# A change to a kernel

A Trainium2 kernel in raw Bass. Each change is traced through the code before it is run; then its result is given, and at the end why.

## The inputs

From the reference program:

~~~python
D_MODEL = 1024
BATCH = 1
SEQ = 256
DEPTH = 2
DEC_BATCH = 8
DEC_SEQ = 4
PAST_LEN = 2048
PAGE_SIZE = 128
A_WIDTH = D_MODEL
A_GROUPS = 8
A_GROUP_DIM = A_WIDTH // A_GROUPS
A_CHUNK = 128
R_HEADS = 4
R_QK_DIM = D_MODEL // R_HEADS
R_V_DIM = 2 * R_QK_DIM
R_QK_WIDTH = R_HEADS * R_QK_DIM
R_V_WIDTH = R_HEADS * R_V_DIM
R_CHUNK = 128
ROPE_BASE = 10000.0
IN_COLS = 2 * A_WIDTH + 2 * R_QK_WIDTH + 2 * R_V_WIDTH + 2 * D_MODEL
N_GROUPS = 4
EXPERTS_PER_GROUP = 8
N_EXPERTS = N_GROUPS * EXPERTS_PER_GROUP
TOP_K = 2
EXPERT_DIM = 256
EPS = 1e-6
kernel_name = "hybrid_gmlp_retention_hmoe_decode_step"
_drawn_inputs = setup_inputs
def setup_inputs(seed: int = 0) -> dict:
    key = jax.random.key(seed)
    ks = jax.random.split(key, 24)
    nrm = jax.random.normal
    D = D_MODEL
    f32 = jnp.float32
    return {
        "x_prompt": nrm(ks[0], (BATCH, SEQ, D), f32),
        "x_sample": nrm(ks[1], (DEC_BATCH, DEC_SEQ, D), f32),
        "state_ret": 0.05 * nrm(ks[2], (DEPTH, DEC_BATCH, R_HEADS, R_QK_DIM, R_V_DIM), f32),
        "c_prompt": nrm(ks[3], (BATCH, D), f32),
        "c_sample": nrm(ks[4], (DEC_BATCH, D), f32),
        "w_mod": 0.5 * D ** -0.5 * nrm(ks[5], (DEPTH, D, 6 * D), f32),
        "b_mod": 0.02 * nrm(ks[6], (DEPTH, 6 * D), f32),
        "norm1_g": 1.0 + 0.02 * nrm(ks[7], (DEPTH, D), f32),
        "w_in": D ** -0.5 * nrm(ks[8], (DEPTH, D, IN_COLS), f32),
        "ln_v_g": 1.0 + 0.02 * nrm(ks[9], (DEPTH, A_WIDTH), f32),
        "ln_v_b": 0.02 * nrm(ks[10], (DEPTH, A_WIDTH), f32),
        "w_s": A_CHUNK ** -0.5 * nrm(ks[11], (DEPTH, A_GROUPS, A_CHUNK, A_CHUNK), f32),
        "b_s": 1.0 + 0.02 * nrm(ks[12], (DEPTH, A_GROUPS, A_CHUNK), f32),
        "w_a_out": A_WIDTH ** -0.5 * nrm(ks[13], (DEPTH, A_WIDTH, D), f32),
        "w_b_out": R_V_WIDTH ** -0.5 * nrm(ks[14], (DEPTH, R_V_WIDTH, D), f32),
        "w_o": D ** -0.5 * nrm(ks[15], (DEPTH, D, D), f32),
        "norm2_g": 1.0 + 0.02 * nrm(ks[16], (DEPTH, D), f32),
        "w_router_group": D ** -0.5 * nrm(ks[17], (DEPTH, D, N_GROUPS), f32),
        "b_router_group": 0.01 * nrm(ks[18], (DEPTH, N_GROUPS), f32),
        "w_router_expert": D ** -0.5 * nrm(ks[19], (DEPTH, D, N_EXPERTS), f32),
        "b_router_expert": 0.01 * nrm(ks[20], (DEPTH, N_EXPERTS), f32),
        "w_gate": D ** -0.5 * nrm(ks[21], (DEPTH, N_EXPERTS, D, EXPERT_DIM), f32),
        "w_up": D ** -0.5 * nrm(ks[22], (DEPTH, N_EXPERTS, D, EXPERT_DIM), f32),
        "w_down": EXPERT_DIM ** -0.5 * nrm(ks[23], (DEPTH, N_EXPERTS, EXPERT_DIM, D), f32),
        "final_g": 1.0 + 0.02 * nrm(jax.random.fold_in(key, 99), (D,), f32),
    }
def setup_inputs(seed=0):
    import zlib
    import numpy as np
    out = dict(_drawn_inputs(seed))
    spreads = {}
    factors = {'ln_v_g': 2.761,
     'ln_v_b': 2.86,
     'b_s': 7.474,
     'norm2_g': 3.329,
     'b_router_group': 8.0,
     'b_router_expert': 6.963,
     'final_g': 2.856}
    for name, (base, spread) in spreads.items():
        noise = np.random.default_rng([zlib.crc32(name.encode()), seed]).standard_normal(out[name].shape)
        drawn = base * np.exp(spread * noise) if base else spread * noise
        out[name] = __import__('jax').numpy.asarray(drawn.astype(out[name].dtype))
    for name, factor in factors.items():
        out[name] = (out[name] * factor).astype(out[name].dtype)
    return out
~~~

## The kernel

This version passes the check below. Parts that the changes do not touch are left out, as marked.

~~~python
import math
from contextlib import ExitStack
import numpy as np
import concourse.bass as bass
from concourse import mybir
D = 1024
SEQ = 256
DEPTH = 2
NB, NT = 8, 4
NS = NB * NT
TOK = SEQ + NS
PAST = 2048
P = 128
KT = D // P
HEADS, DK, DV = 4, 256, 512
QKW, VW = HEADS * DK, HEADS * DV
GROUPS, PER_GROUP, FE = 4, 8, 256
NE = GROUPS * PER_GROUP
# ... lines 19 to 24 left out
PACK = 2 * TOK
HEAD = TOK + CAP
TAIL = PACK - HEAD
HGW = PACK + OCAP
# ... lines 29 to 31 left out
SLOT_STEPS = (
    [("mod", i) for i in range(MODS)] + [(kind, i) for kind in ("v", "u", "ga", "a", "q", "k") for i in range(2)]
    + [("vr", i) for i in range(4)] + [("gr", i) for i in range(4)] + [("st", i) for i in range(NB)]
    + [("gb", 0), ("gb", 1)] + [("b", i) for i in range(4)] + [("o", 0), ("o", 1)]
# ... lines 36 to 41 left out
def layer_steps(l):
    early = [("mod", (0, i)) for i in range(4)] + [("fold", "start"), ("scale", 1), ("affine", 1)] if l == 0 else [("affine", 1)]
    begin = [("rstd", 1)] + early
# ... lines 45 to 50 left out
    columns = [(kind, i) for kind in ("q", "k") for i in range(2)] + [("vr", i) for i in range(4)]
    spread = []
    for n, step in enumerate(columns):
        spread += [step] + late[n:n + 1]
        if n == min(len(late), len(columns) - 1):
            spread += [("fold", "token"), ("scale", 2)]
# ... lines 57 to 64 stand in the diff
    ahead = [("mod", (1, i)) for i in range(4)] if l == 0 else [("mod", (1, 10)), ("mod", (1, 11)), ("busy", 8), ("busy", 6)]
    group = ("fold", "next" if l == 0 else "gate")
    route = (
        [("ssq", 2), ("o", 0), ("o", 1), ahead[0], ("rstd", 2), ahead[1], ("busy", 6), ("affine", 2), ("logits", 0), ("htok", 0)]
        + [ahead[2]] + ([("busy", 3)] if l == 0 else []) + [("place", 0), ahead[3], ("gather", 0), ("offsets", 0), group]
# ... lines 70 to 83 left out
def tiles_of(step, l):
    kind, i = step
    if kind in ("v", "vr", "gr"):
        return ["p0", "p1", "s"]
    if kind in ("u", "ga", "a", "q", "k", "gb", "o"):
        return ["c0", "c1", "c2", "c3"]
    if kind == "mod":
        return ["modp"]
    if kind == "b":
        return ["c0", "c1"]
# ... lines 94 to 109 stand in the diff
    return ["t"]
TILES, used = {}, [0] * 8
def use(key, b):
    TILES[key] = (b, used[b])
    used[b] += 1
# ... lines 115 to 121 left out
for _l in range(DEPTH):
    if _l == 0:
        use((0, "ss1"), YBANK)
    for _s in STEPS[_l]:
        if _s[0] == "ssq":
            use((_l, "ss2"), YBANK)
        if _s == ("st", 0):
# ... lines 129 to 132 left out
        if _s[0] == "mod" or _s[0] == "fold" and waiting is not None and FOLD_OF[waiting[1][1]][0:2] == (_l, _s[1]):
            use_fold(YBANK if _s in (("fold", "next"), ("fold", "gate")) else None)
# ... lines 135 to 150 left out
for _l in range(DEPTH):
    for _s in STEPS[_l]:
        kind, i = _s
# ... lines 154 to 156 left out
        elif _s in SLOT_OF:
            LOADS.append((_l, _s))
            if kind != "st":
                LAST_TILE[_l, _s] = (_l, _s, tiles_of(_s, _l)[-1])
    for _p in range(PAIRS):
        for _q in range(3):
            LOADS.append((_l, ("pair", _p, _q)))
            LAST_TILE[_l, ("pair", _p, _q)] = (_l, ("pair", _p), "gu" if _q < 2 else "y1")
# ... lines 165 to 173 left out
for _key in LOADS:
    if _key[1][0] == "st":
# ... lines 176 to 179 left out
    l, step = key
# ... lines 181 to 183 left out
    if step[0] == "pair":
        return l * LAYER_SLOTS + TOKEN_SLOTS + 3 * step[1] + step[2]
    return l * LAYER_SLOTS + SLOT_OF[step]
CONSTS = {}
_at = 0
# ... lines 189 to 196 stand in the diff
    CONSTS[_name] = (_at, _width)
    _at += _width
CW = _at
CFIRST = P + ROWS + 1
PFIRST = 6 * KT + 2 * KT
PARAMS = {}
_at = 0
for _name, _width in [
    ("bmod", 6 * KT), ("g1", KT), ("g2", KT), ("lng", D), ("lnb", D), ("lngs", 2 * P), ("lnbs", 2 * P),
    ("bs", 8 * P), ("wst", 8 * P), ("bss", 8 * NS), ("wss", 2 * NS), ("wr", KT * 36), ("br", 1),
# ... lines 207 to 209 left out
PW = _at
def decay(head):
    return math.log1p(-(2.0 ** (-5 - head)))
def constants():
    f = np.float32
    c = np.zeros((P, CW), f)
    def put(name, value):
        at, width = CONSTS[name]
        c[:, at:at + width] = np.asarray(value, f).reshape(P, width)
    p = np.arange(P)
    put("ident", np.eye(P))
    put("modfold", (p[:, None] % NS == np.arange(ROWS)[None, :]))
    put("tri", p[:, None] < p[None, :])
    put("tri_copies", p[:, None] < p[None, :] % NS)
    put("tri_incl", p[:, None] <= p[None, :])
    put("fold", (p[:, None] % NS == p[None, :] % NS) * 0.25)
    half = DK // 2
    inv_freq = np.power(f(10000.0), -np.arange(half, dtype=f) / f(half)).astype(f)
    pos = np.concatenate([np.arange(SEQ), np.tile(PAST + np.arange(NT), NB)]).astype(f)
    angle = (inv_freq[:, None] * pos[None, :]).astype(f)
    put("cos", np.cos(angle))
    put("sin", np.sin(angle))
    g = np.array([decay(h) for h in range(HEADS)])
# ... lines 233 to 240 stand in the diff
    h, b, s = p // NS, p % NS // NT, p % NT
    same = (h[:, None] == h[None, :]) & (b[:, None] == b[None, :]) & (s[None, :] >= s[:, None])
# ... lines 243 to 248 stand in the diff
    put("iota8", np.broadcast_to(np.arange(8) - 64, (P, 8)))
    e = np.arange(NE)
    put("iota32", np.broadcast_to(e - 576, (P, NE)))
    put("base32", np.broadcast_to(e * CAP, (P, NE)))
    put("slotcol", p)
    put("eps", np.full(P, EPS))
    put("half", np.full(P, -0.5))
    put("novr", np.broadcast_to(np.arange(NOVER), (P, NOVER)))
    put("gurow", np.broadcast_to(TOKEN_SLOTS + e // 2 * 3 + e % 2, (P, NE)))
    put("drow", np.broadcast_to(TOKEN_SLOTS + e // 2 * 3 + 2, (P, NE)))
    put("dhalf", np.broadcast_to(e % 2, (P, NE)))
    return c
QK_AT = 0
MERGED_AT = QK_AT + 2 * KT * TOK
VV_AT = MERGED_AT + KT * TOK
SG_AT = VV_AT + 2 * VW + DV
WORK = SG_AT + 2 * VW + DV
TURNS = 6
SUM_BANKS = (6, 7, 2, 3, 4, 5)
VARS = 3 + 2 * HEADS + 1
LN_DONE = 3
B_DONE = 2 * HEADS + 1
NORMS = 2 * DEPTH
SAMPLES = slice(SEQ, TOK)
TTILES = ((0, P), (1, P), (2, NS))
def build(nc, stream, consts, params, x_in, c_in, gfin, y_out, state_out, state_sample_out, v_out):
    f32, i32 = mybir.dt.float32, mybir.dt.int32
    ALU, ACT, AX = mybir.AluOpType, mybir.ActivationFunctionType, mybir.AxisListType
    with ExitStack() as ctx:
        def sb(name, shape, dt=f32):
            return ctx.enter_context(nc.sbuf_tensor(name, shape, dt))
        def sem(name):
            return ctx.enter_context(nc.semaphore(name))
        ring = [sb(f"ring{r}", [P, SLOT]) for r in range(RING)]
        cst = sb("cst", [P, CW])
        prm = sb("prm", [P, PW])
        xT = sb("xT", [P, KT, TOK])
        hT = sb("hT", [P, KT, TOK])
        cT = sb("cT", [P, KT, 32])
        mods = sb("mods", [P, DEPTH, 6 * KT, ROWS])
        bias_next = sb("bias_next", [P, 6 * KT])
        scaled = sb("scaled", [P, KT, ROWS])
        modp = sb("modp", [P, 2, 512])
        ones = sb("ones", [P, P])
        spare = sb("spare", [P, 1])
        work = sb("work", [P, WORK])
        rope = sb("rope", [P, 2, TOK])
        stats = sb("stats", [P, 2, 6])
# ... lines 297 to 304 stand in the diff
        novf = sb("novf", [1, 2])
        novi = sb("novi", [1, 2], i32)
        otab = sb("otab", [1, 4, NOVER], i32)
        offi = sb("offi", [1, NE], i32)
        gfs = sb("gfs", [P, KT])
        ovd = sb("ovd", [P, KT * TOK])
        slotcol = sb("slotcol_now", [P, 1])
        ps = [ctx.enter_context(nc.psum_tensor(f"ps{b}", [P, 512], f32)) for b in range(8)]
        def C(name):
            at, width = CONSTS[name]
            return cst[:, at:at + width]
        def R(name):
            at, width = PARAMS[name]
            return prm[:, at:at + width]
        def cut(ap, *shape):
            if len(shape) == 1:
                return ap
            names = "abc"[:len(shape)]
            return ap.rearrange(f"p ({' '.join(names)}) -> p {' '.join(names)}", **dict(zip(names, shape)))
        def W(at, *shape):
            return cut(work[:, at:at + int(np.prod(shape))], *shape)
        qT = W(QK_AT, KT, TOK)
        kT = W(QK_AT + KT * TOK, KT, TOK)
        bT = W(QK_AT, 2 * KT, TOK)
        merged = W(MERGED_AT, KT, TOK)
        vn = W(VV_AT, 2, D)
        vns = W(VV_AT + 2 * D, 2, P)
        uT = W(VV_AT + 2 * D + 2 * P, KT, TOK)
        vr = W(VV_AT, 2, VW)
        vrs = W(VV_AT + 2 * VW, DV)
        sgb = cut(ovd[:, :], KT, TOK)
        sg = W(SG_AT, 2, VW)
        sgs = W(SG_AT + 2 * VW, DV)
        mixed = W(SG_AT, 512)
# ... lines 339 to 345 stand in the diff
            place[0] += int(np.prod(shape))
            return W(at, *shape)
        xs = [W(0, KT, P)]
        ovw = work[:, KT * P:KT * P + SLOT]
        psel = X(3, PACK)
        htok = X(3, D)
# ... lines 352 to 360 left out
        yslot = X(D)
        first_xs = cut(yslot, KT, P)
        part = X(TOK)
        diag = cut(prm[:, bs_at:bs_at + 3 * 4 * P], 3 * 4, P)
        over_hid = cut(ovd[:, 2 * D:2 * D + 4 * 64], 4, 64)
# ... lines 366 to 394 left out
        var_ready = sem("var_ready")
        rstd_ready = sem("rstd_ready")
        ln_ready = sem("ln_ready")
        fold_ready = sem("fold_ready")
        v_stored = sem("v_stored")
# ... lines 400 to 406 stand in the diff
        x_ready = sem("x_ready")
        exp_in = sem("exp_in")
        exp_out = sem("exp_out")
        counts_ready = sem("counts_ready")
        offsets_ready = sem("offsets_ready")
# ... lines 412 to 428 left out
        def wait_reads(eng, keys, free=None):
            least = {}
            for key in keys:
                b, u = TILES[key]
                least[b] = max(least.get(b, 0), u + 1)
            if free is not None:
                b, u = TILES[free]
                least[b] = max(least.get(b, 0), u)
            for b, value in least.items():
                if value > 0:
                    eng.wait_ge(acc_free[b], value)
        def wait_free(pe, key, reads=()):
            wait_reads(pe, reads, free=key)
            return ps[bank(key)]
        def wait_made(eng, key):
            b, u = TILES[key]
            eng.wait_ge(acc_ready[b], u + 1)
            return ps[b]
        def made(ins, key):
            ins.then_inc(acc_ready[bank(key)], 1)
        def taken(ins, key):
            ins.then_inc(acc_free[bank(key)], 1)
# ... lines 451 to 454 left out
        def tiles(l, step, names):
            return [(l, step, name) for name in names]
        def mod_of(l):
            return mods[:, l, :, :]
        def row(ap, index):
            return ap[bass.ds(index, 1), :, :].rearrange("o p w -> (o p) w")
        block = ctx.enter_context(nc.Block())
        @block.sync
        def _(sp):
            def load(n):
                sp.dma_start(ring[n % RING][:, :], row(stream, row_of(LOADS[n]))).then_inc(slot_loaded[n % RING], 16)
            def load_half(n, half):
                cols = slice(half * SLOT // 2, (half + 1) * SLOT // 2)
                landed = rest_of_slot if half else slot_loaded
                sp.dma_start(ring[n % RING][:, cols], row(stream, row_of(LOADS[n]))[:, cols]).then_inc(landed[n % RING], 16)
            sp.dma_start(cT[:, :, :], c_in).then_inc(c_loaded, 16)
            sp.dma_start(xT[:, :, :], x_in).then_inc(x_loaded, 16)
            sp.dma_start(prm[:, 0:PFIRST], params[0, :, 0:PFIRST]).then_inc(head_loaded, 16)
# ... lines 473 to 476 left out
            for n in range(RING, len(LOADS)):
                if n == RING + 1:
                    sp.dma_start(cst[:, CFIRST:CW], consts[:, CFIRST:CW]).then_inc(rest_loaded, 16)
                    sp.dma_start(gfs[:, :], gfin).then_inc(rest_loaded, 16)
                    sp.dma_start(prm[:, PFIRST:PW], params[0, :, PFIRST:PW]).then_inc(params_loaded[0], 16)
# ... lines 482 to 499 left out
            sp.wait_ge(rf_stored, 16 * HEADS * DEPTH)
        @block.gpsimd
        def _(pool):
# ... lines 503 to 505 left out
            def inverse_root(l, n):
# ... lines 507 to 512 left out
                pool.tensor_tensor(rstd[:, m:m + 1], rstd[:, m:m + 1], C("half"), ALU.pow).then_inc(rstd_ready, 1)
            for l in range(DEPTH):
                if l > 0:
                    pool.wait_ge(x_ready, (norm_of(l, 1) - 1) * KT + 1)
                    pool.dma_start(prm[:, PFIRST:PW], params[l, :, PFIRST:PW]).then_inc(params_loaded[l], 16)
                pool.wait_ge(params_loaded[l], 16)
                wss = cut(R("wss"), 2, NS)
                mask = C("mixmask").rearrange("p (o t) -> p o t", o=1).broadcast_to([P, 2, NS])
                pool.tensor_tensor(wss, wss, mask, ALU.mult).then_inc(mask_ready, 1)
# ... lines 522 to 525 left out
                for step in STEPS[l]:
# ... lines 527 to 531 left out
                    elif step == ("lnfold", 1):
# ... lines 533 to 535 left out
                        pool.dma_start(row(v_out, l), work[:, VV_AT + 2 * D:VV_AT + 2 * D + 2 * P]).then_inc(v_stored, 16)
                        pool.memset(prm[:, ln_at:ln_at + 2 * D], 0.0).then_inc(qm_zero, 1)
                    elif kind == "st":
                        if i == 0:
                            wait_reads(pool, [(l, ("kts", 0), "t")])
                        for b in range(2) if i == 0 else range(i + 1, min(i + 2, NB)):
                            if b >= 2:
                                wait_made(pool, (l, ("st", b - 2), f"1{HEADS - 1}"))
                            pool.tensor_tensor(kzm[:, b % 2, :], kzs[:, :], C("zetas")[:, b:b + 1].broadcast_to([P, DK]), ALU.mult).then_inc(kzm_ready, 1)
# ... lines 545 to 561 left out
                if l + 1 < DEPTH:
                    pool.dma_start(prm[:, 0:PFIRST], params[l + 1, :, 0:PFIRST]).then_inc(head_next, 16)
                first = pool.value_load(novi[0:1, 0:1], min_val=0, max_val=DEPTH * NOVER)
                number = pool.value_load(novi[0:1, 1:2], min_val=0, max_val=NOVER)
                with pool.If(number > 0):
                    wait_made(pool, (l, ("pair", 0), f"g{KT // 2 - 1}"))
                    with pool.Fori(0, number) as n:
# ... lines 569 to 574 left out
                        pool.dma_start(ovw, row(stream, l * LAYER_SLOTS + gu)).then_inc(over_gu_loaded, 16)
                        pool.wait_ge(over_down_made, o + 1)
                        pool.dma_start(ovd[:, 0:2 * D], halves[bass.ds(l * LAYER_SLOTS + dn, 1), bass.ds(half, 1), :, :].rearrange("s q p w -> (s q p) w")).then_inc(over_down_loaded, 16)
# ... lines 578 to 582 left out
        def _(pe):
            pending = []
            def mm(out, lhsT, rhs, start, stop, **k):
                return nc.tensor.matmul(out, lhsT, rhs, start=start, stop=stop, **k)
# ... lines 587 to 647 left out
            def gather(keys, four, cols, at):
                for k in range(4 * four, 4 * four + 4):
                    out = wait_free(pe, keys[k % 4]) if at == 0 else ps[bank(keys[k % 4])]
# ... lines 651 to 666 left out
            for l in range(DEPTH):
                for step in STEPS[l]:
# ... lines 669 to 704 left out
                    elif kind == "mix":
# ... lines 706 to 713 left out
                        made(last, (l, step, "t"))
                    elif kind == "mixs":
                        pe.wait_ge(ln_ready, l * LN_DONE + 3)
                        out = wait_free(pe, (l, step, "t"))
                        for s in range(2):
                            last = mm(out[:, s * NS:s * NS + NS], vns[32 * i:32 * i + 32, s, :],
                                      R("wss")[32 * i:32 * i + 32, s * NS:s * NS + NS], True, True)
                        made(last, (l, step, "t"))
                    elif kind == "kts":
                        out = wait_free(pe, (l, step, "t"), [(l, (m, s), f"c{c}") for m in "qk" for s in range(2) for c in range(4)])
                        for dt in range(2):
                            for h in range(HEADS):
                                last = mm(out[32 * h:32 * h + 32, dt * P:dt * P + P], kT[:, 2 * h + dt, SAMPLES], C("ident"),
                                          True, True, skip_group_check=True)
                        made(last, (l, step, "t"))
                    elif kind == "scs":
                        out = wait_free(pe, (l, step, "t"))
                        for dt in range(2):
                            for h in range(HEADS):
                                last = mm(out[32 * h:32 * h + 32, 0:NS], kT[:, 2 * h + dt, SAMPLES], qT[:, 2 * h + dt, SAMPLES],
                                          dt == 0, dt == 1, skip_group_check=True)
                        made(last, (l, step, "t"))
                    elif kind == "kt":
                        out = wait_free(pe, (l, step, "t"))
                        for c in range(2):
                            for dt in range(2):
                                last = transposed(out[:, (2 * c + dt) * P:(2 * c + dt) * P + P], kT[:, 2 * i + dt, c * P:c * P + P], C("ident"))
                        made(last, (l, step, "t"))
                    elif kind == "sc":
# ... lines 743 to 771 stand in the diff
                            wait_free(pe, (l, "ysample"), [(l, ("scs", 0), "t")] + [(l, ("vr", m), "s") for m in range(4)])
                            mm(out[:, :], scs[:, :], vrs, True, False, skip_group_check=True)
                            pe.wait_ge(qm_ready, l + 1)
                        state = cut(slot(l, step)[:, :], HEADS, 2, DV)
                        def outer(dt):
                            for h in range(HEADS):
                                wait_free(pe, (l, step, f"{dt}{h}"))
                            for h in range(HEADS):
                                key = (l, step, f"{dt}{h}")
                                made(mm(ps[bank(key)][:, :], kzm[32 * h:32 * h + 32, i % 2, dt * P:dt * P + P],
                                        vrs[32 * h:32 * h + 32, :], True, True), key)
                        for dt in range(2):
                            for h in range(HEADS):
                                last = mm(out[32 * h:32 * h + 32, :], qm[:, i, 2 * h + dt, :], state[:, h, dt, :],
                                          False, i == NB - 1 and dt == 1, skip_group_check=True)
                            if i == NB - 1 and dt == 1:
                                made(last, (l, "ysample"))
                            if dt == 0:
                                pe.wait_ge(kzm_ready, l * NB + i + 1)
                            outer(dt)
                    elif kind == "bts":
# ... lines 793 to 796 left out
                        made(last, (l, step, "t"))
# ... lines 798 to 848 left out
                    elif kind == "gather":
                        pe.wait_ge(sel_ready, l * 2 + 1)
                        for four in range(2):
# ... lines 852 to 857 left out
                            else:
                                wait_reads(pe, tiles(l, ("htok", 0), [f"h{j}" for j in range(5)]))
# ... lines 860 to 862 left out
                for p in range(PAIRS):
# ... lines 864 to 876 left out
                    if p == 0:
# ... lines 878 to 885 left out
                        with pe.If(number > 0):
                            wait_reads(pe, tiles(l, pair, [f"g{n}" for n in range(KT // 2)] + ["bc0", "bc1", "bc2"]))
# ... lines 888 to 913 left out
                    if p >= 1:
                        wait_reads(pe, tiles(l, ("pair", p - 1), ("y0", "y1")))
# ... lines 916 to 923 left out
                    w = cut(slot(l, ("pair", p, 2))[:, :], 2, 2, D)
                    wait_rest(l, ("pair", p, 2))
                    for half in range(2):
# ... lines 927 to 931 left out
                        made(last, (l, pair, f"y{half}"))
# ... lines 933 to 935 left out
                wait_reads(pe, tiles(l, ("pair", PAIRS - 1), ("y0", "y1")))
# ... lines 937 to 947 left out
        def _(act):
            def apply(out, in_, func, **k):
                return act.activation(out, in_, func, **k)
            def store_state(l, b):
                wait_reads(act, [(l, ("st", b), f"1{HEADS - 1}")])
# ... lines 953 to 960 stand in the diff
                else:
                    act.wait_ge(x_ready, (m - 1) * KT + f + 1)
                apply(square[2 - (m + 1) % 2][:, f, :], xT[:, f, :], ACT.Square).then_inc(square_ready, 1)
            def load_sqrt():
                apply(spare[:, :], C("eps"), ACT.Sqrt)
            def root(key):
                out = wait_made(act, key)
                taken(apply(rms, out[:, 0:TOK], ACT.Sqrt, scale=1.0 / D, bias=C("eps")), key)
            def mod_out(l, step):
                out = wait_made(act, (l, step, "modp"))
                taken(apply(modp[:, MOD_TURN[step[1]] % 2, :], out[:, :], ACT.Copy), (l, step, "modp"))
            def silu_gate(out, dst, experts):
                gate = cut(out, experts, 2, 64)[:, :, 0, :]
                return apply(dst, gate, ACT.Silu)
            def windows(l, p):
                if p == 0:
                    act.wait_ge(offsets_ready, l + 1)
                    wait_reads(act, tiles(l, ("gather", 0), [f"g{k}" for k in range(KT)]))
                if p == 1:
                    wait_reads(act, tiles(l, ("pair", 0), [f"g{k}" for k in range(KT // 2)]))
                    act.wait_ge(tables_ready, l + 1)
                at = [act.value_load(offi[0:1, 2 * p + q:2 * p + q + 1], min_val=0, max_val=PACK) for q in range(2)]
                for q in range(2):
                    last = apply(xs_of(p)[:, :, CAP * q:CAP * q + CAP], hg[:, :, bass.ds(at[q], CAP)], ACT.Copy)
                last.then_inc(xs_ready, 1)
            act.wait_ge(c_loaded, 16)
            apply(cT[:, :, :], cT[:, :, :], ACT.Silu).then_inc(silu_c_ready, 1)
            act.wait_ge(head_loaded, 48)
            load_sqrt()
            for l in range(DEPTH):
                n_var = 3
                for step in STEPS[l]:
# ... lines 993 to 1009 left out
                    elif kind == "v":
                        for tt in range(2):
                            out = wait_made(act, (l, step, f"p{tt}"))
                            taken(apply(vn[:, tt, i * 512:i * 512 + 512], out[:, :], ACT.Gelu_apprx_tanh), (l, step, f"p{tt}"))
                        out = wait_made(act, (l, step, "s"))
                        taken(apply(vns[:, i, :], out[:, 0:P], ACT.Gelu_apprx_tanh), (l, step, "s"))
                    elif kind == "u":
                        if l == 0 and i == 0:
                            act.wait_ge(rest_loaded, 32)
                        for c in range(4):
                            out = wait_made(act, (l, step, f"c{c}"))
                            taken(apply(uT[:, 4 * i + c, :], out[:, 0:TOK], ACT.Gelu_apprx_tanh), (l, step, f"c{c}"))
                    elif kind in ("ga", "gb"):
                        dst = merged if kind == "ga" else sgb
                        for c in range(4):
                            out = wait_made(act, (l, step, f"c{c}"))
                            taken(apply(dst[:, 4 * i + c, :], out[:, 0:TOK], ACT.Sigmoid), (l, step, f"c{c}"))
                    elif kind in ("vr", "gr"):
                        if step == ("vr", 0):
                            act.wait_ge(v_stored, l * 16 + 16)
                        dst, dsts, func = (vr, vrs, ACT.Copy) if kind == "vr" else (sg, sgs, ACT.Silu)
                        for tt in range(2):
                            out = wait_made(act, (l, step, f"p{tt}"))
                            heads = cut(dst[:, tt, :], HEADS, DV)[:, :, i * P:i * P + P]
                            taken(apply(heads, cut(out[:, :], HEADS, P), func), (l, step, f"p{tt}"))
                        out = wait_made(act, (l, step, "s"))
                        taken(apply(dsts[:, i * P:i * P + P], out[:, 0:P], func), (l, step, "s"))
                    elif kind == "st" and i >= 1:
                        store_state(l, i - 1)
                    elif kind == "kts":
                        out = wait_made(act, (l, step, "t"))
# ... lines 1041 to 1062 stand in the diff
                        wait_reads(act, [(l, "ysample")])
                        act.wait_ge(rstd_ready, l * VARS + n_var + 1)
                        apply(sgs, sgs, ACT.Copy, scale=rstd[:, n_var % 2:n_var % 2 + 1]).then_inc(b_ready, 1)
                        n_var += 1
                    elif kind == "bts":
                        out = wait_made(act, (l, step, "t"))
                        for c in range(4):
                            dst = bT.rearrange("p (h c) t -> p h c t", c=4)[:, :, c, SAMPLES]
                            last = apply(dst, cut(out[:, c * P:c * P + P], HEADS, NS), ACT.Copy)
                        taken(last, (l, step, "t"))
                    elif kind == "bt" and i % 2 == 0:
                        out = wait_made(act, (l, step, "t"))
                        tt, q = i // 4, i % 4
                        taken(apply(bT[:, 4 * q:4 * q + 4, tt * P:tt * P + P], cut(out[:, :], 4, P), ACT.Copy), (l, step, "t"))
# ... lines 1077 to 1081 left out
                    elif kind == "logits":
                        out = wait_made(act, (l, step, "lg"))
                        apply(lgs[0:36, 0:2, :], cut(out[0:36, 0:SEQ], 2, P), ACT.Identity, bias=R("br")[0:36, :])
                        copies = cut(out[0:36, SAMPLES], 1, NS).broadcast_to([36, 4, NS])
                        taken(apply(cut(lgs[0:36, 2, :], 4, NS), copies, ACT.Identity, bias=R("br")[0:36, :]), (l, step, "lg"))
                    elif kind == "htok":
                        for j in range(5):
                            out = wait_made(act, (l, step, f"h{j}"))
                            if j < 4:
                                tt, half = j // 2, j % 2
                                taken(apply(htok[:, tt, half * 512:half * 512 + 512], out[:, :], ACT.Copy), (l, step, f"h{j}"))
                            else:
                                taken(apply(htok[:, 2, 0:2 * P], out[:, 0:2 * P], ACT.Copy), (l, step, f"h{j}"))
                    elif kind == "gather":
                        for n in range(2):
                            act.wait_ge(exp_in, l * 2 + n + 1)
                            if n == 0:
                                apply(eg, g4, ACT.Exp).then_inc(exp_out, 1)
                            else:
                                apply(col[:, 8, :], col[:, 7, :], ACT.Exp).then_inc(exp_out, 1)
# ... lines 1102 to 1106 left out
                for p in range(PAIRS):
# ... lines 1108 to 1110 left out
                    if p == 0:
# ... lines 1112 to 1121 left out
                        with act.If(number > 0):
                            wait_reads(act, tiles(l, pair, [f"g{k}" for k in range(KT // 2)]))
                            with act.Fori(0, number) as n:
# ... lines 1125 to 1127 left out
                                apply(xs[0][:, :, :], hg[:, :, bass.ds(at, OCAP)], ACT.Copy).then_inc(over_xs_ready, 1)
# ... lines 1129 to 1131 left out
                                apply(hidT[:, :], ps[3][:, 0:2 * P], ACT.Copy).then_inc(over_hidden, 1)
                                act.wait_ge(over_down_made, o + 2)
                                apply(yslot[:, 0:512], ps[4][:, :], ACT.Copy).then_inc(over_hidden, 1)
# ... lines 1135 to 1140 left out
                    out = wait_made(act, (l, pair, "y0"))
# ... lines 1142 to 1153 left out
        def _(dve):
# ... lines 1155 to 1189 left out
            def scale(l, n):
# ... lines 1191 to 1219 left out
                        dve.tensor_scalar(psel[:, tt, cols], C("iota")[:, cols], packed[:, 0, tt:tt + 1], None, ALU.is_equal)
# ... lines 1221 to 1223 left out
                        last = dve.scalar_tensor_tensor(sel, C("iota")[:, cols], packed[:, 1, tt:tt + 1], sel, ALU.is_equal, ALU.add)
# ... lines 1225 to 1283 left out
            def places(l):
# ... lines 1285 to 1301 left out
                dve.tensor_copy(nbb[0:NE, :], diff[0:NE, 2:3].broadcast_to([NE, P])).then_inc(counts_ready, 1)
# ... lines 1303 to 1317 left out
            def offsets(l):
# ... lines 1319 to 1340 left out
                dve.wait_ge(rf_stored, (l + 1) * 16 * HEADS)
# ... lines 1342 to 1376 left out
            for l in range(DEPTH):
                n_var = 3
                for step in STEPS[l]:
# ... lines 1380 to 1465 left out
                    elif kind in ("q", "k"):
                        dst = qT if kind == "q" else kT
                        for pair in range(2):
# ... lines 1469 to 1471 left out
                            y1, y2 = dst[:, 2 * h, :], dst[:, 2 * h + 1, :]
                            dve.tensor_tensor(y1, x1, C("cos"), ALU.mult)
# ... lines 1474 to 1477 left out
                            taken(dve.tensor_tensor(y1, y1, rope[:, 0, :], ALU.subtract), (l, step, f"c{2 * pair}"))
                            taken(dve.tensor_tensor(y2, y2, rope[:, 1, :], ALU.add), (l, step, f"c{2 * pair + 1}"))
                            settle()
                    elif kind == "scs":
                        dve.wait_ge(qm_zero, l + 1)
                        xis = C("xis").rearrange("p (m b t) -> p m b t", m=KT, b=NB)
                        for b in range(NB):
                            last = dve.tensor_tensor(qm[:, b, :, NT * b:NT * b + NT], qT[:, :, SEQ + NT * b:SEQ + NT * b + NT], xis[:, :, b, :], ALU.mult)
                        last.then_inc(qm_ready, 1)
                        out = wait_made(dve, (l, step, "t"))
                        each = out[:, 0:NS].rearrange("p (o t) -> p o t", o=1).broadcast_to([P, HEADS, NS])
# ... lines 1489 to 1498 stand in the diff
                        settle()
                        out = wait_made(dve, key)
                        moments_of([out[:, :]], n_var, l)
                        settle()
                        rows = sg[:, c, i * DV:i * DV + DV]
                        if step == ("r1", 0):
# ... lines 1505 to 1515 stand in the diff
                            for h in range(HEADS):
                                key = (l, step, f"{dt}{h}")
                                out = wait_made(dve, key)
                                taken(dve.scalar_tensor_tensor(state[:, h, dt, :], state[:, h, dt, :], math.exp(decay(h) * NT), out[:, :], ALU.mult, ALU.add), key)
                    elif kind == "ysum":
# ... lines 1521 to 1531 left out
                    elif kind == "b":
                        for c in range(2):
                            f = 2 * i + c
                            if f == 0:
                                wait_reads(dve, [(l, ("gb", s), f"c{cc}") for s in range(2) for cc in range(4)])
# ... lines 1537 to 1552 left out
                for p in range(PAIRS):
# ... lines 1554 to 1558 left out
                    if p == 0:
                        wait_reads(dve, tiles(l, pair, ("bc0", "bc1", "bc2")))
# ... lines 1561 to 1592 left out
                    out = wait_made(dve, (l, pair, "y1"))
                    taken(dve.tensor_copy(yslot[:, 512:1024], out[:, :]), (l, pair, "y1"))
# ... lines 1595 to 1629 left out
        for (kind, i), n in SLOT_OF.items():
# ... lines 1631 to 1659 left out
        def put(name, value):
            at, width = PARAMS[name]
            params[ll][:, at:at + width] = value.reshape(P, width)
# ... lines 1663 to 1707 left out
~~~

## The check

Each version is built for the chip and then run in the instruction-level simulator with its race detector on. The run must end, and the outputs must be finite and agree with the reference within bounds. A version can fail by a data race, a semaphore race, a deadlock, NaN or inf, wrong values, a read of memory that it has not written, or a refusal by the build. The simulator fills memory that was never written with NaN and refuses most reads of bytes that still belong to an earlier tile.

## Change 1, to the kernel above

~~~diff
--- before.py
+++ after.py
@@ -57,8 +57,8 @@
     retention = (
         [("kts", 0), ("scs", 0), ("kt", 0), ("sc", 0)]
         + [("gr", 0), ("st", 0), ("gr", 1), ("st", 1), ("gr", 2), ("st", 2), ("gr", 3), ("st", 3)]
-        + [("r1", 0), ("gb", 0), ("st", 4), ("y", 0), ("kt", 1), ("sc", 1), ("st", 5), ("r1", 1), ("y", 1)]
-        + [("kt", 2), ("sc", 2), ("st", 6), ("r1", 2), ("y", 2), ("kt", 3), ("sc", 3), ("st", 7), ("r1", 3), ("y", 3)]
+        + [("r1", 0), ("gb", 0), ("st", 4), ("y", 0), ("f", 0), ("fout", 0), ("kt", 1), ("sc", 1), ("st", 5), ("r1", 1), ("y", 1), ("f", 1), ("fout", 1)]
+        + [("kt", 2), ("sc", 2), ("st", 6), ("r1", 2), ("y", 2), ("f", 2), ("fout", 2), ("kt", 3), ("sc", 3), ("st", 7), ("r1", 3), ("y", 3), ("f", 3), ("fout", 3)]
         + [("ysum", 0), ("gb", 1), ("bts", 0)] + [("bt", i) for i in range(8)]
         + [("b", i) for i in range(4)]
     )
@@ -94,16 +94,18 @@
     if kind == "st":
         return [f"{dt}{h}" for dt in range(2) for h in range(HEADS)]
     if kind == "r1":
-        return ["r0", "r1", "y0"]
+        return ["y0"]
     if kind == "y":
-        return ["y1", "f0", "f1"]
+        return ["y1"]
+    if kind == "f":
+        return ["f0", "f1"]
     if kind == "htok":
         return ["lgt"] + [f"h{j}" for j in range(5)]
     if kind == "place":
         return ["pos", "cnt"]
     if kind == "gather":
         return [f"g{k}" for k in range(KT // 2)] + ["ob"] + [f"g{k}" for k in range(KT // 2, KT)]
-    if kind in ("ysum", "offsets", "ssq", "scale", "affine", "fold", "rstd", "busy"):
+    if kind in ("ysum", "offsets", "ssq", "scale", "affine", "fold", "rstd", "busy", "fout"):
         return []
     if kind == "logits":
         return ["lg"]
@@ -189,8 +191,8 @@
 for _name, _width in [
     ("ident", P), ("modfold", ROWS), ("eps", 1),
     ("tri", P), ("tri_incl", P), ("tri_copies", P), ("fold", P), ("cos", TOK), ("sin", TOK),
-    ("decay", HEADS * P), ("xi", HEADS * P), ("xis", 2 * HEADS * NS), ("masks", P), ("mixmask", NS),
-    ("zeta", HEADS), ("zetas", NB), ("iota", PACK), ("iota4", 4), ("iota8", 8), ("iota32", NE),
+    ("decay", 2 * HEADS * P), ("xis", 2 * HEADS * NS), ("masks", P), ("mixmask", NS),
+    ("zeta", HEADS), ("zeta0", HEADS), ("zetas", NB), ("iota", PACK), ("iota4", 4), ("iota8", 8), ("iota32", NE),
     ("base32", NE), ("slotcol", 1), ("half", 1), ("novr", NOVER), ("gurow", NE),
     ("drow", NE), ("dhalf", NE),
 ]:
@@ -233,8 +235,8 @@
     d = p[None, :] - p[:, None]
     scale = DK ** -0.5
     dec = np.where(d[:, None, :] >= 0, np.exp(g[None, :, None] * np.maximum(d, 0)[:, None, :]), 0.0) * scale
-    put("decay", dec)
-    put("xi", np.broadcast_to(np.exp(g[:, None] * (p + 1.0)), (P, HEADS, P)))
+    cross = np.exp(g[None, :, None] * (P + d)[:, None, :]) * scale
+    put("decay", np.concatenate([dec, cross], axis=2))
     t4 = np.arange(NT)
     xis = np.broadcast_to(np.exp(g[:, None] * (t4 + 1.0))[None, :, None, None, :], (P, HEADS, 2, NB, NT))
     put("xis", xis)
@@ -243,6 +245,7 @@
     put("masks", np.where(same, np.exp(g[h][:, None] * np.maximum(s[None, :] - s[:, None], 0)), 0.0) * scale)
     put("mixmask", same[:NS, :NS][p % NS])
     put("zeta", np.exp(g[None, :] * (P - 1.0 - p[:, None])) * scale)
+    put("zeta0", np.exp(g[None, :] * (2 * P - 1.0 - p[:, None])) * scale)
     put("zetas", (b[:, None] == np.arange(NB)[None, :]) * np.exp(g[h] * (NT - 1.0 - s))[:, None] * scale)
     put("iota", np.broadcast_to(np.arange(PACK), (P, PACK)))
     put("iota4", np.broadcast_to(np.arange(4) - 64, (P, 4)))
@@ -297,8 +300,7 @@
         moments = sb("moments", [P, 4, 2])
         rstd = sb("rstd", [P, 2])
         kz = sb("kz", [P, 2, DK])
-        scT = sb("scT", [P, 2, P])
-        qx = sb("qx", [P, 2, P])
+        scT = sb("scT", [P, 3, P])
         kzs = sb("kzs", [P, DK])
         kzm = sb("kzm", [P, 2, DK])
         scs = sb("scs", [P, P])
@@ -339,7 +341,7 @@
         rms = rope[:, 1, :]
         ln_at, bs_at = PARAMS["lng"][0], PARAMS["bs"][0]
         qm = cut(prm[:, ln_at:ln_at + 2 * D], NB, KT, NS)
-        r1 = cut(prm[:, bs_at:bs_at + 2 * D], 2, 2, DV)
+        rf = cut(prm[:, bs_at:bs_at + 2 * D], 2, 2, DV)
         place = [0]
         def X(*shape):
             at = place[0]
@@ -400,7 +402,6 @@
         mask_ready = sem("mask_ready")
         qm_zero = sem("qm_zero")
         qm_ready = sem("qm_ready")
-        qx_ready = sem("qx_ready")
         kzm_ready = sem("kzm_ready")
         rf_stored = sem("rf_stored")
         b_ready = sem("b_ready")
@@ -743,29 +744,25 @@
                         out = wait_free(pe, (l, step, "t"))
                         for c in range(2):
                             for dt in range(2):
-                                last = mm(out[:, c * P:c * P + P], kT[:, 2 * i + dt, c * P:c * P + P],
-                                          qT[:, 2 * i + dt, c * P:c * P + P], dt == 0, dt == 1)
+                                last = mm(out[:, 2 * c * P:2 * P + c * P], kT[:, 2 * i + dt, c * P:c * P + P],
+                                          qT[:, 2 * i + dt, c * P:2 * P], dt == 0, dt == 1)
                         made(last, (l, step, "t"))
                     elif kind == "r1":
                         values = vr[:, 0, i * DV:i * DV + DV]
-                        for dt in range(2):
-                            key = (l, step, f"r{dt}")
-                            out = wait_free(pe, key, [(l, ("kt", i), "t")] + [(l, ("vr", n), t) for n in range(4) for t in ("p0", "p1")])
-                            made(mm(out[:, :], kz[:, 0, dt * P:dt * P + P], values, True, True), key)
-                        out = wait_free(pe, (l, step, "y0"), [(l, ("sc", i), "t")])
+                        out = wait_free(pe, (l, step, "y0"), [(l, ("sc", i), "t")] + [(l, ("vr", n), t) for n in range(4) for t in ("p0", "p1")])
                         made(mm(out[:, :], scT[:, 0, :], values, True, True), (l, step, "y0"))
                     elif kind == "y":
-                        values = vr[:, 1, i * DV:i * DV + DV]
                         out = wait_free(pe, (l, step, "y1"))
-                        mm(out[:, :], scT[:, 1, :], values, True, False)
-                        pe.wait_ge(qx_ready, l * HEADS + i + 1)
+                        for c in range(2):
+                            last = mm(out[:, :], scT[:, 1 + c, :], vr[:, c, i * DV:i * DV + DV], c == 0, c == 1)
+                        made(last, (l, step, "y1"))
+                    elif kind == "f":
+                        keys = kz
                         for dt in range(2):
-                            wait_reads(pe, [(l, ("r1", i), f"r{dt}")])
-                            last = mm(out[:, :], qx[:, dt, :], r1[:, i % 2, dt, :], False, dt == 1)
-                        made(last, (l, step, "y1"))
-                        for dt in range(2):
-                            out = wait_free(pe, (l, step, f"f{dt}"))
-                            made(mm(out[:, :], kz[:, 1, dt * P:dt * P + P], values, True, True), (l, step, f"f{dt}"))
+                            out = wait_free(pe, (l, step, f"f{dt}"), [(l, ("kt", i), "t")])
+                            for c in range(2):
+                                last = mm(out[:, :], keys[:, c, dt * P:dt * P + P], vr[:, c, i * DV:i * DV + DV], c == 0, c == 1)
+                            made(last, (l, step, f"f{dt}"))
                     elif kind == "st":
                         out = ps[YBANK]
                         if i == 0:
@@ -953,8 +950,8 @@
                 r = LOAD_AT[l, ("st", b)] % RING
                 act.dma_start(row(state_sample_out, l * NB + b), ring[r][:, :]).then_inc(state_stored[r], 16)
             def store_final(l, h):
-                wait_reads(act, tiles(l, ("y", h), ("f0", "f1")))
-                act.dma_start(row(state_out, l * HEADS + h), r1[:, h % 2, :, :].rearrange("p d e -> p (d e)")).then_inc(rf_stored, 16)
+                wait_reads(act, tiles(l, ("f", h), ("f0", "f1")))
+                act.dma_start(row(state_out, l * HEADS + h), rf[:, h % 2, :, :].rearrange("p d e -> p (d e)")).then_inc(rf_stored, 16)
             def square_of(m, f):
                 if m == 0:
                     act.wait_ge(x_loaded, 16)
@@ -1041,22 +1038,26 @@
                         taken(apply(kzs[:, :], out[:, 0:DK], ACT.Copy), (l, step, "t"))
                     elif kind == "kt":
                         out = wait_made(act, (l, step, "t"))
-                        taken(apply(kz[:, :, :], cut(out[:, :], 2, DK), ACT.Copy, scale=C("zeta")[:, i:i + 1]), (l, step, "t"))
+                        keys = kz
+                        apply(keys[:, 0, :], out[:, 0:DK], ACT.Copy, scale=C("zeta0")[:, i:i + 1])
+                        taken(apply(keys[:, 1, :], out[:, DK:2 * DK], ACT.Copy, scale=C("zeta")[:, i:i + 1]), (l, step, "t"))
                     elif kind in ("r1", "y"):
                         if kind == "r1":
-                            if i >= 2:
-                                act.wait_ge(rf_stored, l * (16 * HEADS) + 16 * (i - 1))
                             if i >= 1:
                                 store_final(l, i - 1)
-                            for dt in range(2):
-                                out = wait_made(act, (l, step, f"r{dt}"))
-                                taken(apply(r1[:, i % 2, dt, :], out[:, :], ACT.Copy), (l, step, f"r{dt}"))
                         c = 0 if kind == "r1" else 1
                         wait_reads(act, [(l, step, f"y{c}")])
                         act.wait_ge(rstd_ready, l * VARS + n_var + 1)
                         rows = sg[:, c, i * DV:i * DV + DV]
                         apply(rows, rows, ACT.Copy, scale=rstd[:, n_var % 2:n_var % 2 + 1]).then_inc(b_ready, 1)
                         n_var += 1
+                    elif kind == "fout":
+                        if i >= 2:
+                            act.wait_ge(rf_stored, l * (16 * HEADS) + 16 * (i - 1))
+                        for dt in range(2):
+                            key = (l, ("f", i), f"f{dt}")
+                            out = wait_made(act, key)
+                            taken(apply(rf[:, i % 2, dt, :], out[:, :], ACT.Copy), key)
                     elif kind == "ysum":
                         store_final(l, HEADS - 1)
                         store_state(l, NB - 1)
@@ -1489,10 +1490,9 @@
                         taken(dve.tensor_tensor(cut(scs[:, :], HEADS, NS), each, cut(C("masks"), HEADS, NS), ALU.mult), (l, step, "t"))
                     elif kind == "sc":
                         out = wait_made(dve, (l, step, "t"))
-                        mask = C("decay")[:, i * P:i * P + P].rearrange("p (o t) -> p o t", o=1).broadcast_to([P, 2, P])
-                        taken(dve.tensor_tensor(scT[:, :, :], cut(out[:, 0:2 * P], 2, P), mask, ALU.mult), (l, step, "t"))
-                        xi = C("xi")[:, i * P:i * P + P].rearrange("p (o t) -> p o t", o=1).broadcast_to([P, 2, P])
-                        dve.tensor_tensor(qx[:, :, :], qT[:, 2 * i:2 * i + 2, P:2 * P], xi, ALU.mult).then_inc(qx_ready, 1)
+                        mask = C("decay")[:, 2 * i * P:2 * i * P + 2 * P]
+                        dve.tensor_tensor(scT[:, 0:2, :], cut(out[:, 0:2 * P], 2, P), cut(mask, 2, P), ALU.mult)
+                        taken(dve.tensor_tensor(scT[:, 2, :], out[:, 2 * P:3 * P], mask[:, 0:P], ALU.mult), (l, step, "t"))
                     elif kind in ("r1", "y"):
                         c = 0 if kind == "r1" else 1
                         key = (l, step, f"y{c}")
@@ -1505,11 +1505,6 @@
                             wait_reads(dve, [(l, ("gr", n), t) for n in range(4) for t in ("p0", "p1")])
                         taken(dve.scalar_tensor_tensor(rows, out[:, :], moments[:, n_var % 2, 0:1], rows, ALU.subtract, ALU.mult), key)
                         n_var += 1
-                        if kind == "y":
-                            for dt in range(2):
-                                out = wait_made(dve, (l, step, f"f{dt}"))
-                                r = r1[:, i % 2, dt, :]
-                                taken(dve.scalar_tensor_tensor(r, r, math.exp(decay(i) * P), out[:, :], ALU.mult, ALU.add), (l, step, f"f{dt}"))
                     elif kind == "st":
                         state = cut(ring[LOAD_AT[l, step] % RING][:, :], HEADS, 2, DV)
                         for dt in range(2):
~~~

### Trace

**1. The diff, hunk by hunk.**
- Steps: `("f", i)` and `("fout", i)` follow each `("y", i)`.
- `tiles_of`: r1 keeps `y0`, y keeps `y1`, f gets `f0`,`f1`, fout gets none.
- Constants: `decay` becomes 2·4·128 = 1024 wide, `xi` goes, `zeta0` (4 wide) arrives; their values change.
- Buffers: `scT` goes to 3·128 columns, `qx` goes, and `r1` is renamed `rf` over the same `prm` bytes.
- Semaphores: `qx_ready` goes.
- PE: sc writes three blocks of one bank; r1 loses its state product; y adds a second score product; f sums over both chunks.
- ACT: `store_final` keys on f; kt scales in two instructions; the `rf_stored` wait moves from r1 to fout.
- DVE: sc makes two products; the state update goes.

**2. Do the constants still fit their slots?** For head i, `dec` and `cross` are each [128, 4, 128], and concatenation on axis 2 gives [128, 4, 256], which reshapes to 1024 columns. `C("decay")[:, 2 * i * P:2 * i * P + 2 * P]` for i = 3 is 768:1024, the end exactly. `cst` grows by 4 columns and scT plus qx shrink from 512 to 384, so space falls. The new names precede neither `eps` nor the CFIRST boundary.

**3. Is the arithmetic the same?** Old cross term: exp(g(tq+1))·exp(g(127−tk))·scale = exp(g(128+tq−tk))·scale. New: `np.exp(g[None, :, None] * (P + d)...) * scale` with d = tq−tk. Equal. Old final state: exp(128g) times zeta for chunk 0, plus zeta for chunk 1. `zeta0` is exp(g(255−p))·scale, which is that product. Values agree.

**4. sc in PSUM.** c = 0 writes `out[:, 0:2 * P + 0]`, 256 columns, from q columns 0:256; c = 1 writes `out[:, 256:384]` from q 128:256. The widths match. Does the start of c = 1 spoil c = 0? The Trainium skill's PSUM page says `first_mm` clears bits across the bank, not data; both dt passes of c = 0 are issued by then, so nothing more is added there. DVE reads 0:256 and 256:384, all written. Its operands are one PSUM tensor and one SBUF tensor, which is legal for VectorE. Block 0 takes dec, 1 takes cross, 2 takes dec through `mask[:, 0:P]`. Correct.

**5. scT reuse.** PE's r1(i) reads block 0 after waiting on the sc take, which rides on the second DVE product. y(i) reads blocks 1 and 2. sc(i+1) on DVE starts with `wait_made` on a tile that PE makes after y(i) and f(i), and matmuls complete in program order. Covered for i = 0, 1 and 3, and for layer 1's first trip.

**6. kz and vr.** f(i) waits `[(l, ("kt", i), "t")]`; the take sits on the second ACT copy, `keys[:, 1, :]`, so both halves precede it on the in-order ACT queue. kt(i+1) rewrites kz only after `wait_made` on a PE tile issued after f(i). r1 kept the waits over all vr tiles p0 and p1, which cover the later y and f reads. The dropped `qx_ready` has no surviving wait in the diff.

**7. Can f and fout deadlock?** PE makes y1, then f0 and f1. ACT's y(i) waits for DVE's take of y1 and for rstd, then fout takes both f tiles. `store_final(i-1)` at r1(i) waits for takes that ACT itself made in the preceding fout. No cycle appears in the printed lines; the bank assignment is left out.

**8. rf reuse by head parity.** fout(i) writes `rf[:, i % 2, dt, :]`; the DMA from store_final(i−2) read the same half. The guard is `act.wait_ge(rf_stored, l * (16 * HEADS) + 16 * (i - 1))`. Which increments may be pending when it runs? ACT order in layer 0:
- r1(1): `store_final(0)` issued, +16.
- fout(1): i = 1, no wait; writes half 1.
- r1(2): `store_final(1)` issued, +16; it waits only for ACT's takes of f tiles, not for `rf_stored`.
- fout(2): wait `rf_stored >= 16`, then write half 0.

At that wait both stores are issued. Previously r1(2) waited for 16 first and only then issued `store_final(1)`, so only store 0 could meet it. Now store 1's increments can count too.

**9. Does anything else prove store 0 done before fout(2)?** Between them ACT passes kt(1), r1(1), y(1), fout(1), kt(2), r1(2) and y(2), plus `st` steps waiting for their own tiles. None of the printed waits is on `rf_stored`. DVE's `rf_stored` wait, `(l + 1) * 16 * HEADS`, comes in `offsets`, after all heads. Is the queue order an answer? Both DMAs leave from ACT, but the Trainium skill's DMA page says completion is not FIFO per issuing engine, and that two DMAs in flight on one semaphore can let a `16·(k+1)` wait pass before DMA k has landed. With 16 engines, store 0 may have added 10 and store 1 added 6, giving 16 while store 0 still reads rf half 0. So the wait can be met by different increments.

**10. Middle and last trips.** fout(3) waits for 32 with stores 0, 1 and 2 issued, since r1(3) issues `store_final(2)` first; up to 48 increments may contribute. Layer 1 repeats this with 80 and 96. Step 8 holds twice per layer. The other printed `rf_stored` waits, sp's and DVE's, are for totals of every store issued so far, so they are unambiguous.

**11. Remaining places.** The bytes of `rf` cover bs and wst in `prm`; first write is now fout(0), later than r1(0) was, and behind PE's f(0), hence after the mix matmuls. `store_final(3)` in ysum follows fout(3). qT is no longer read by DVE in sc, which only loosens ordering for bT.

**12. Weighing.** Values, shapes, scT, kz and bank waits close on printed lines. What stays open is the moved wait: in fout(2), `rf_stored >= 16` with stores 0 and 1 both outstanding. The unordered increments exist in program structure, independent of timing, so a race detector should meet the ambiguous wait there. The consequent overwrite of rf during store 0's read is a data race behind it, possible rather than certain. The forecast is a semaphore race at fout(2) of layer 0; a pass would require the checker to credit the two ACT-queue stores with an order.

Verdict before the run: it fails with a semaphore race (chance of passing: 14 in 100).

### Result

The version failed with a semaphore race.

~~~text
SemaphoreRace: Activation (I-7425) waits for semaphore $153 rf_stored >= 16, which can be met by Activation (I-7399) (incremented it to 16) and also by Activation (I-7417) (incremented it to 32): on hardware the wait may pass after either.
~~~

## Trying a fix

Step 8 of the trace found this fault: `rf_stored >= 16` is the wait in layer 0's `fout(2)`, and I-7399 and I-7417, ending at 16 and 32, are `store_final(0)` and `store_final(1)`. The wait must precede `store_final(i - 1)` on the Activation queue, for i = 3 too.

~~~diff
--- before.py
+++ after.py
@@ -1044,4 +1044,6 @@
                     elif kind in ("r1", "y"):
                         if kind == "r1":
+                            if i >= 2:
+                                act.wait_ge(rf_stored, l * (16 * HEADS) + 16 * (i - 1))
                             if i >= 1:
                                 store_final(l, i - 1)
@@ -1053,6 +1055,4 @@
                         n_var += 1
                     elif kind == "fout":
-                        if i >= 2:
-                            act.wait_ge(rf_stored, l * (16 * HEADS) + 16 * (i - 1))
                         for dt in range(2):
                             key = (l, ("f", i), f"f{dt}")
~~~

At `r1(2)` only store 0 of the layer has been issued, and at `r1(3)` only stores 0 and 1, so the thresholds 16, 32, 80 and 96 each equal every increment issued so far. `fout(i)` follows on the same queue and still finds its half of `rf` released. No deadlock arises, since the stores awaited were already issued. The remaining risk is a second fault in left-out lines, such as bank order for the new `f` tiles. Chance of passing: 90 in 100.

The patched version passed the check.

The run confirms that moving the wait removes the race, and nothing else failed behind it; the patched version was not run on a chip. The patch cures the fault, but "must precede" is too strong: one semaphore for each half of `rf` would also do. It gives up the overlap of `store_final(i - 2)` with `store_final(i - 1)`, and holds Activation before the scaling in `r1(i)`. The change itself stays whole.

## Why change 1 failed

The rule comes from the Trainium skill's DMA page: increments of two DMAs in flight on one semaphore can fill each other's count, and completion is not FIFO per issuing engine. An increment beyond the count is safe when it is ordered after the wait, or after the increments that the wait counts. Before the change the wait stood ahead of the next store, which gave that order. By that page a chip could pass the wait early and overwrite `rf` while store 0 still reads it; not run on a chip.

The trace in hindsight. The forecast was right. Step 8 decided it by listing Activation's order of stores and waits, and step 9 closed the escape through queue order. One detail of step 9 is false: it lists kt(1) among what Activation passes between store 0 and fout(2), but `("kt", 1)` stands before `("r1", 1)`, which issues store 0; the conclusion does not depend on it. The count in step 10 holds: three stores are issued before fout(3), so 48. The result settles step 12's doubt whether the checker credits an order to the increments of these two stores from one queue at this wait: it does not. The overwrite of `rf` that step 12 put behind the wait was not reported; the patched version orders it by the same moved wait. Step 7 left the bank assignment open, as those lines are not printed; the patched version, with the same steps and tiles, ran to the end.

To carry over. When a wait on a shared DMA semaphore moves later on its queue, list the DMAs that raise the semaphore and may be issued before its new place: if one beyond the threshold is ordered neither after the wait nor after the increments that the wait counts, the count no longer names the transfer it was meant to prove.
